# A change to a kernel

A Trainium2 kernel in raw Bass. Each change is traced through the code before it is run; then its result is given, and at the end why.

## The inputs

From the reference program:

~~~python
D_MODEL = 1024
BATCH = 1
SEQ = 1024
DEPTH = 2
DEC_BATCH = 8
DEC_SEQ = 4
PAST_LEN = 256
PAGE_SIZE = 128
NSA_HEADS = 8
NSA_KV_HEADS = 2
HEAD_DIM = 64
NSA_WIDTH = NSA_HEADS * HEAD_DIM
NSA_HG = NSA_HEADS // NSA_KV_HEADS
CMP_BLOCK = 32
CMP_HIDDEN = 2 * HEAD_DIM
SEL_BLOCK = 64
TOP_N = 16
WINDOW = 512
Q_BLOCK = 128
FORCE_BONUS = 1.0e4
ROPE_THETA = 10000.0
SSD_HEADS = 16
SSD_HEAD_DIM = 64
SSD_INNER = SSD_HEADS * SSD_HEAD_DIM
SSD_GROUPS = 2
SSD_STATE = 128
SSD_CONV = 4
SSD_CONV_CH = SSD_INNER + 2 * SSD_GROUPS * SSD_STATE
SSD_CHUNK = 64
GLA_HEADS = 4
GLA_DK = 128
GLA_DV = 256
GLA_KEY_WIDTH = GLA_HEADS * GLA_DK
GLA_VAL_WIDTH = GLA_HEADS * GLA_DV
GLA_GATE_RANK = 16
GLA_TAU = 16.0
GLA_CHUNK = 32
N_EVEN = (DEPTH + 1) // 2
N_ODD = DEPTH // 2
EVEN_SPLIT = [NSA_WIDTH, 3 * NSA_HEADS, 6 * NSA_KV_HEADS * HEAD_DIM, NSA_WIDTH,
              SSD_INNER, SSD_CONV_CH, SSD_HEADS]
EVEN_IN = sum(EVEN_SPLIT)
MIX_EVEN = NSA_WIDTH + SSD_INNER
F32 = jnp.float32
~~~

The reference program's inputs, by name, type and shape:

~~~text
x_prompt: float32 [1, 1024, 1024]
x_sample: float32 [8, 4, 1024]
c_prompt: float32 [1, 1024]
c_sample: float32 [8, 1024]
cache_nsa: float32 [1, 20, 128, 4, 2, 64]
cache_nsa_win: float32 [1, 8, 256, 2, 2, 64]
state_ssd_conv: float32 [1, 8, 3, 1536]
state_ssd: float32 [1, 8, 16, 64, 128]
state_gla: float32 [1, 8, 4, 128, 256]
page_table: int32 [8, 2]
norm_w: float32 [2, 1024]
w_mod: float32 [2, 1024, 3072]
b_mod: float32 [2, 3072]
w_in_even: float32 [1, 1024, 4392]
w_out_even: float32 [1, 1536, 1024]
nsa_cmp_pe: float32 [1, 2, 32, 64]
nsa_cmp_w1: float32 [1, 2, 2048, 128]
nsa_cmp_w2: float32 [1, 2, 128, 64]
ssd_conv_w: float32 [1, 4, 1536]
ssd_conv_b: float32 [1, 1536]
ssd_dt_bias: float32 [1, 16]
ssd_a_log: float32 [1, 16]
ssd_d: float32 [1, 16]
ssd_norm_w: float32 [1, 1024]
w_in_odd: float32 [1, 1024, 3088]
gla_w_gate2: float32 [1, 16, 512]
gla_b_gate: float32 [1, 512]
gla_norm_w: float32 [1, 256]
w_out_odd: float32 [1, 1024, 1024]
final_norm_w: float32 [1024]
~~~

## The kernel

This version passes the check below. Parts that the changes do not touch are left out, as marked.

~~~python
from contextlib import ExitStack
import numpy as np
import concourse.bass as bass
from concourse import mybir
F32 = mybir.dt.float32
F32R = mybir.dt.float32r
BF16 = mybir.dt.bfloat16
I32 = mybir.dt.int32
ALU = mybir.AluOpType
ACT = mybir.ActivationFunctionType
AX = mybir.AxisListType
P = 128
D = 1024
KD = D // P
TP = 1024
DB, DS = 8, 4
TS = DB * DS
T = TP + TS
NTP = TP // P
NT = NTP + 1
PAST = 256
# ... lines 22 to 24 left out
H, G, HD = 8, 2, 64
HG = H // G
CB = 32
NCP = TP // CB
NCS = PAST // CB
WIN = 512
# ... lines 31 to 45 left out
NKEY = TP + DB * PAST
# ... lines 47 to 105 left out
def new_sem(nc, name):
    BLOCK_SEMS.append(nc.alloc_semaphore(name))
    return BLOCK_SEMS[-1]
# ... lines 109 to 116 left out
def mm(nc, out, lhsT, rhs, start, stop):
    return nc.tensor.matmul(out, lhsT, rhs, start=start, stop=stop, skip_group_check=True)
# ... lines 119 to 142 left out
        last = nc.tensor.transpose(e.ps[:, b, at + half * P:at + (half + 1) * P], mrow[:, half, :], e.ident)
# ... lines 144 to 154 left out
def block_load(nc, e, hT):
    with ExitStack() as ctx:
        def sb(name, shape, dt=F32):
            return ctx.enter_context(nc.sbuf_tensor(name, shape, dt))
# ... lines 159 to 164 left out
        consts_in, masks_in, c_in, vec_in = (new_sem(nc, s) for s in ("consts_in", "masks_in", "c_in", "vec_in"))
        x_in = [new_sem(nc, f"x_in{m}") for m in range(NT)]
        wmod_in = [[new_sem(nc, f"w_mod_in{i}{half}") for half in range(2)] for i in range(2)]
        names = ("x_transposed", "h_copied_dve", "h_copied_act", "c_vec_transposed", "c_T_ready", "c_T_zeroed", "mod_done", "mod_rows_ready", "mod_turned", "mod_taken",
                 "x_squared", "x_var", "x_std", "x_scaled", "ss_zeroed")
        xt_done, copied_dve, copied_act, cv_done, c_ready, c_zeroed, mod_done, mod_rows, mod_turned, mod_taken, squared, var_ready, std_ready, scaled, ss_zeroed = \
            (new_sem(nc, s) for s in names)
        BATCHES = ((0, 4), (4, NT))
        with nc.Block() as block:
# ... lines 174 to 190 left out
            def _(pool):
                nc.gpsimd.memset(cT[:, 9 * KD:], 0.0).then_inc(c_zeroed, 1)
                nc.gpsimd.memset(ss[:, :], 1.0).then_inc(ss_zeroed, 1)
                for name, src in (("b_mod", e.b_mod.rearrange("l (f p) -> (l f) p", p=P)),
# ... lines 195 to 201 left out
                    pool.dma_start(vrows[s:t, :], src).then_inc(vec_in, 16)
# ... lines 203 to 299 left out
def load_page(sp, e, A, numbers, i):
    number = sp.value_load(numbers[0:1, i:i + 1], min_val=0, max_val=NPOOL - 1)
    src = e.cache_nsa[0][bass.ds(number, 1), :, :, :, :].rearrange("n t a g d -> (n t) (a g d)")
    sp.dma_start(page_slot(A, i)[:, 0:512], src).then_inc(A.page_in[i % 4], 16)
    sp.dma_start(page_slot(A, i)[:, 512:768], e.cache_nsa_win[0, i // NPG, (i % NPG) * PAGE:(i % NPG + 1) * PAGE].rearrange("t a g d -> t (a g d)")).then_inc(A.page_in[i % 4], 16)
def block_attn_proj(nc, e, hT, A):
    cols = ATTN_COLS
    with ExitStack() as ctx:
        def sb(name, shape, dt=F32):
            return ctx.enter_context(nc.sbuf_tensor(name, shape, dt))
# ... lines 310 to 312 left out
        numbers, pt_in = sb("page_numbers_first", [1, DB * NPG], I32), new_sem(nc, "page_table_first_in")
        t1, t2 = sb("rope_t1", [P, 2, 512]), sb("rope_t2", [P, 2, 512])
        proj_done, q_freed, kv_freed = (new_sem(nc, s) for s in ("attn_proj_done", "q_bank_freed", "kv_bank_freed"))
        rot_mult, rot_done = new_sem(nc, "rope_mult"), new_sem(nc, "rope_done")
        tr_done, tr_act, tr_dve = (new_sem(nc, s) for s in ("attn_transposed", "attn_T_copied_act", "attn_T_copied_dve"))
        rows_out, pe_ready = e.stored["kv_rows"], new_sem(nc, "pe_T_ready")
        samples_modulated, modulated_dve, modulated_act = (new_sem(nc, "h_modulated_" + s) for s in ("samples", "dve", "act"))
        BY_DVE = 5
        def qrot(m):
            return A.cmpT[:, m // 4, TP + (m % 4) * 512:TP + (m % 4 + 1) * 512] if m < NTP else qrot8[:, :]
        part, fold_bank = A.oT[:, 0, 0:1024].rearrange("p (a n) -> p a n", a=2), (7, 6, 7)
        part_ready, fold_done = new_sem(nc, "attn_parts_ready"), new_sem(nc, "attn_parts_folded")
        def bank_freed(eng, g):
# ... lines 326 to 330 left out
            else:
                eng.wait_ge(kv_freed, (c - 1) * NT + x)
        with nc.Block() as block:
            @block.sync
            def _(sp):
# ... lines 336 to 341 left out
                for b in range(DB):
                    sp.dma_start(e.outs[5][0, b, 0:PAST - DS].rearrange("t a g d -> t (a g d)"),
                                 e.cache_nsa_win[0, b, DS:PAST].rearrange("t a g d -> t (a g d)")).then_inc(rows_out, 16)
                sp.wait_ge(proj_done, 2 * NT)
                wv = e.w_in_even[0, :, E_ZA:E_ZB].rearrange("(k p) n -> p k n", p=P)
# ... lines 347 to 363 stand in the diff
                    s, n = cols[c]
                    pe.wait_ge(w_in[c % 2], 16 * (c // 2 + 1))
                    for x in range(NT):
# ... lines 367 to 371 left out
                        for k in range(KD):
# ... lines 373 to 377 left out
                            if x == 0:
                                j = k % 4
                                last = mm(nc, e.ps[32 * j:32 * (j + 1), g % 4, 0:n], hT[:, k, TP:T], w[:, c % 2, k, 0:n], k < 4, k >= 4)
# ... lines 381 to 391 left out
                def turn(i, source):
# ... lines 393 to 397 left out
                    for j in range(4):
                        s = source(m, r, j)
                        b, at = (4 + i % 2, j) if i < NT or j < 2 else (6 + i % 2, j - 2)
# ... lines 401 to 404 left out
                for m in range(NT):
                    pe.wait_ge(rot_done, m + 1)
                    turn(m, lambda m, r, j: qrot(m)[0:r, j * P:(j + 1) * P])
                project(2)
                pe.wait_ge(kv_freed, 2 * NT)
                for m in range(NT):
                    pe.wait_ge(rot_done, 2 * NT + m + 1)
                    turn(NT + m, lambda m, r, j: A.kvrow[0:r, m, (0, 128, 256, 512)[j]:(128, 256, 384, 640)[j]])
            @block.scalar
            def _(act):
# ... lines 415 to 424 left out
                for k in range(BY_DVE, KD):
                    nc.scalar.activation(hT[:, k, 0:TP], hT[:, k, 0:TP], ACT.Identity, scale=e.mod[:, 0, 8 + k, 0:1], bias=e.mod[:, 0, k, 0:1]).then_inc(modulated_act, 1)
                parts(0)
                parts(1)
                for m in range(NT):
                    src, r = projected(1, m), rows(m)
                    nc.scalar.activation(A.gates[0:r, m, :], src[:, 0:24], ACT.Sigmoid)
                    nc.scalar.copy(A.kvrow[0:r, m, 0:384], src[:, 24:408]).then_inc(kv_freed, 1)
                for m in range(NT):
                    act.wait_ge(tr_done, m + 1)
                    r = rows(m)
                    nc.scalar.mul(A.QT[:, :, m * P:m * P + r], e.ps[:, 4 + m % 2, :].rearrange("p (j t) -> p j t", j=4)[:, :, 0:r], SCALE).then_inc(tr_act, 1)
                parts(2)
                for m in range(NT):
                    src = projected(2, m)
                    nc.scalar.copy(A.kvrow[0:rows(m), m, 384:768], src[:, 0:384]).then_inc(kv_freed, 1)
                for m in range(NT):
                    i, r = NT + m, rows(m)
                    act.wait_ge(tr_done, i + 1)
                    at = m * P if m < NTP else NKEY
                    nc.scalar.copy(A.KT[:, :, at:at + r], e.ps[:, 6 + i % 2, 0:256].rearrange("p (j t) -> p j t", j=2)[:, :, 0:r]).then_inc(tr_act, 1)
            @block.vector
            def _(dve):
                n = [0]
                def rotate(src, m, heads):
                    i, r = n[0], rows(m)
                    if i >= 2:
                        dve.wait_ge(rot_done, i - 1)
# ... lines 453 to 468 left out
                for k in range(BY_DVE):
                    nc.vector.tensor_scalar(hT[:, k, 0:TP], hT[:, k, 0:TP], e.mod[:, 0, 8 + k, 0:1], e.mod[:, 0, k, 0:1], ALU.mult, ALU.add).then_inc(modulated_dve, 1)
# ... lines 471 to 482 left out
                for m in range(NT):
                    dve.wait_ge(kv_freed, m + 1)
                    v = A.kvrow[0:rows(m), m, 0:512].rearrange("p (a x) -> p a x", a=2)[:, :, 0:128].rearrange("p a (b d) -> p a b d", b=2)
                    rotate(v, m, (2, 2))
                for m in range(NT):
                    dve.wait_ge(kv_freed, NT + m + 1)
                    rotate(A.kvrow[0:rows(m), m, 512:640].rearrange("p (a b d) -> p a b d", a=1, b=2), m, (1, 2))
                for m in range(NTP):
# ... lines 491 to 493 left out
                    src = e.ps[:, 4 + i % 2, 0:256].rearrange("p (v n c) -> p v n c", v=2, c=CB)
# ... lines 495 to 497 left out
            def _(pool):
                for i in range(3 * NT):
# ... lines 500 to 507 left out
                    else:
                        out = A.kvrow[0:r, m, 512:640].rearrange("p (a b d) -> p a b d", a=1, b=2)
# ... lines 510 to 512 left out
                    nc.gpsimd.tensor_tensor(out, v1, v2, ALU.add).then_inc(rot_done, 1)
    end_block(nc)
Z_GROUPS = [(hh, c) for c in range(len(CHUNKS)) for hh in range(HG)]
# ... lines 516 to 520 left out
        last = mm(nc, e.ps[:, bank, 0:n], A.w_za[:, k, hh * P:(hh + 1) * P], A.hT[:, k, s:s + n], k == 0, k == KD - 1)
# ... lines 522 to 526 left out
def block_past(nc, e, A):
    NP = DB * NPG
    with ExitStack() as ctx:
        def sb(name, shape, dt=F32):
            return ctx.enter_context(nc.sbuf_tensor(name, shape, dt))
        A.pages.append(sb("page_rows", [P, 2, 768]))
# ... lines 533 to 544 stand in the diff
                def load_w1(n):
                    w1v = e.nsa_cmp_w1[0, n // 2].rearrange("(c d) h -> d c h", d=HD)[:, (n % 2) * CB // 2:(n % 2 + 1) * CB // 2, :]
                    for g in range(G):
                        sp.dma_start(w1[g * HD:(g + 1) * HD, n % 2], w1v).then_inc(w1_in[n % 2], 16)
                sp.dma_start(pt[:, :], e.page_table.rearrange("b n -> (b n)").rearrange("(a n) -> a n", a=1)).then_inc(pt_in, 16)
                sp.wait_ge(pt_in, 16)
                for i in range(PAGES_EARLY, NP):
                    if i >= 4:
                        sp.wait_ge(tr_done, i - 3)
                    load_page(sp, e, A, pt, i)
                    if i == 5:
# ... lines 556 to 564 stand in the diff
                    pe.wait_ge(page_in[i % 4], 32 * (i // 4 + 1))
                    if i >= 2:
                        pe.wait_ge(tr_act, i - 1)
                        pe.wait_ge(tr_dve, i - 1)
                    for j in range(4):
                        s = (0, 128, 256, 512)[j]
                        at = j % 2 * P
                        last = nc.tensor.transpose(e.ps[:, i % 2 + 2 * (j // 2), at:at + P], page_slot(A, i)[:, s:s + P], e.ident)
# ... lines 573 to 593 left out
                pe.wait_ge(hid_ready, 2)
                pe.wait_ge(z_taken, Z_EARLY)
                for g in range(G):
                    mm(nc, e.ps[g * HD:(g + 1) * HD, 6, 0:NKEY // CB], w2[:, 0, :], hid[:, 0, g, :], True, True)
                for g in range(G):
                    for h in range(HG):
                        mm(nc, e.ps[h * 32:(h + 1) * 32, 7, g * HD:(g + 1) * HD], hid[:, 1, g, 0:NCP], w2[:, 1, :], True, True)
# ... lines 601 to 607 stand in the diff
                for i in range(NP):
                    act.wait_ge(tr_done, i + 1)
                    nc.scalar.copy(A.KT[:, :, TP + i * P:TP + (i + 1) * P], e.ps[:, 2 + i % 2, 0:256].rearrange("p (j t) -> p j t", j=2)).then_inc(tr_act, 1)
                    if i % 2 == 0 and i:
                        act.wait_ge(z_done, i // 2)
                        z_silu(nc, e, A, i // 2 - 1, 6 + (i // 2 - 1) % 2).then_inc(z_taken, 1)
                act.wait_ge(z_done, Z_EARLY)
                z_silu(nc, e, A, Z_EARLY - 1, 6 + (Z_EARLY - 1) % 2).then_inc(z_taken, 1)
                for v in range(2):
                    act.wait_ge(w1_used, 2 * (v + 1))
# ... lines 618 to 623 stand in the diff
            def _(dve):
                for i in range(NP):
                    dve.wait_ge(tr_done, i + 1)
                    out = A.cmpT[:, :, TP + i * P:TP + (i + 1) * P].rearrange("p v (n c) -> p v n c", c=CB)
# ... lines 628 to 655 stand in the diff
        z_bank = lambda x: 4 * ((x - Z_EARLY) % 2)
        loads = {0: range(0, DB * NPG, 2), 1: range(1, DB * NPG, 2)}
        value_in = (vpast_in, new_sem(nc, "smp_v_past_in_pool"))
        def load_values(eng, which):
            eng.wait_ge(pt_in, 16)
            for i in loads[which]:
                number = eng.value_load(numbers[0:1, i:i + 1], min_val=0, max_val=NPOOL - 1)
                src = e.cache_nsa[0][bass.ds(number, 1), :, :, :, :].rearrange("n t a g d -> (n t) (a g d)")
                eng.dma_start(vpast[:, i, 0:128], src[:, 384:512]).then_inc(value_in[which], 16)
        with nc.Block() as block:
            @block.sync
            def _(sp):
# ... lines 668 to 692 stand in the diff
                        for b in range(4):
                            at = TP + (4 * f + b) * PAST
                            mm(nc, e.ps[32 * b:32 * (b + 1), 4 * f + br, 0:PAST], lrows[:, 32 * b:32 * (b + 1)], A.KT[:, br, at:at + PAST], True, True)
                        mm(nc, e.ps[:, 4 * f + br, PAST:NK], lrows, A.KT[:, br, NKEY:NKEY + TS], True, False)
                        last = mm(nc, e.ps[:, 4 * f + br, PAST:NK], e.identb, e.B["new"][:, f * TS:(f + 1) * TS], False, True)
                    for b in range(4):
                        at = NCP + (4 * f + b) * NCS
                        last = mm(nc, e.ps[32 * b:32 * (b + 1), 4 * f, NK:NK + NCS], lrows[:, 32 * b:32 * (b + 1)], A.kccT[:, at:at + NCS], True, True)
                    last.then_inc(s_done, 1)
                def gate(x):
                    y = x - Z_EARLY
                    pe.wait_ge(p_ready, min(y + 1, 2))
                    if y >= 2:
# ... lines 706 to 711 stand in the diff
                        for j, (s, n) in enumerate(((0, P), (P, P), (PAST, TS))):
                            nc.tensor.transpose(e.ps[0:n, 4 * f + 2 + br, j * P:(j + 1) * P], p[:, f, br, s:s + n], e.ident)
                    nc.tensor.transpose(e.ps[0:NCS, 4 * f + 2, 384:512], pc[:, f, :], e.ident).then_inc(pt_done, 1)
# ... lines 715 to 717 left out
                for f in range(2):
                    pe.wait_ge(pt_ready, f + 1)
                    for b in range(4):
                        mm(nc, e.ps[32 * b:32 * (b + 1), 4 * f + 1, 0:P], pcT[:, f, 32 * b:32 * (b + 1)], A.vcs[:, 4 * f + b, :], True, True)
                    for br in range(2):
                        out = e.ps[:, 4 * f + 1, (br + 1) * P:(br + 2) * P]
                        mm(nc, out, pT[0:TS, f, br, PAST:384], A.kvrow[0:TS, NTP, (384, 640)[br]:(512, 768)[br]], True, False)
# ... lines 725 to 728 left out
                    last.then_inc(o_done, 1)
# ... lines 730 to 732 left out
            def _(act):
                for f in range(2):
                    act.wait_ge(neg_ready, f + 1)
# ... lines 736 to 738 left out
                    nc.scalar.activation(pc[:, f, :], e.ps[:, 4 * f, NK:NK + NCS], ACT.Exp, bias=neg[:, f, 0:1],
                                         accum_out=den[:, f, 0:1]).then_inc(p_ready, 1)
                for x in range(Z_EARLY, len(Z_GROUPS)):
                    act.wait_ge(z_done, x - Z_EARLY + 1)
                    z_silu(nc, e, A, x, z_bank(x)).then_inc(z_taken, 1)
# ... lines 744 to 754 stand in the diff
                    nc.vector.tensor_reduce(mx[:, f, 1:2], e.ps[:, 4 * f, 0:NK], AX.X, ALU.max)
                    link(nc.vector.tensor_reduce(mx[:, f, 2:3], e.ps[:, 4 * f + 1, 0:NK], AX.X, ALU.max))
                    nc.vector.tensor_scalar(neg[:, f, :], mx[:, f, :], -1.0, None, ALU.mult).then_inc(neg_ready, 1)
                for f in range(2):
                    dve.wait_ge(pt_done, f + 1)
                    for br in range(2):
# ... lines 761 to 767 stand in the diff
                    for g in range(G):
                        last = nc.vector.tensor_scalar(coef[:, f, :, g], den[:, f, :], e.F["own"][:, g:g + 1], None, ALU.mult)
                link(last)
                dve.wait_ge(o_done, 2)
                for i in range(3 * G):
                    for f in range(2):
                        br, g = i // G, i % G
                        o = e.ps[:, 4 * f + 1, br * P + g * HD:br * P + (g + 1) * HD]
                        if i == 0:
                            last = nc.vector.tensor_scalar(acc[:, f, :], o, coef[:, f, br, g:g + 1], None, ALU.mult)
                        else:
                            last = nc.vector.scalar_tensor_tensor(acc[:, f, :], o, coef[:, f, br, g:g + 1], acc[:, f, :], ALU.mult, ALU.add)
                        if i == 3 * G - 1:
                            last.then_inc(acc_done, 1)
# ... lines 782 to 786 left out
def heads_together(i):
    return max(1, HG // (i + 1)) if i < 2 else 1
def attention_units():
    units = []
    for i in range(NTP):
        units.append(("cmp", i, 0, 0))
        units += [("att", i, br, hh) for br in range(2) for hh in range(0, HG, heads_together(i))]
# ... lines 794 to 796 left out
def block_attn_prompt(nc, e, A, S):
    units = attention_units()
    at = {(kind, i, br, hh + x): n for n, (kind, i, br, hh) in enumerate(units) for x in range(heads_together(i) if kind == "att" else 1)}
# ... lines 800 to 812 left out
    lows, counts, banks, before, small = [], [], [], [], 0
    for n, (kind, i, br, hh) in enumerate(units):
# ... lines 815 to 856 left out
    with ExitStack() as ctx:
        def sb(name, shape, dt=F32):
            return ctx.enter_context(nc.sbuf_tensor(name, shape, dt))
        p, pT = sb("p_att", [P, 2, G, 1024]), sb("p_T_att", [P, 8, 512])
        scaled, coefT = sb("o_scaled", [P, 2, 3, 512]), sb("coef_T", [P, 2, 512])
        mx, neg = sb("row_max_cmp", [P, 2, H]), A.peT[:, 0:4 * G * HG].rearrange("p (a h) -> p a h", a=4)
        den, coef = sb("den_att", [P, 2, 3, H]), sb("coef_att", [P, 2, 3, H])
        wm, mrow = sb("w_mod_late", [P, KD, 512]), sb("mod_rows_late", [P, 2, P])
        old, old_mask = sb("old_scores", [P, G, P]), sb("old_mask", [P, P])
        old_done, old_taken, old_joined, mask_ready = (new_sem(nc, s) for s in ("old_scores_done", "old_scores_taken", "old_scores_joined", "old_mask_ready"))
        wm_in, gates_saved = new_sem(nc, "w_mod_late_in"), new_sem(nc, "gates_saved")
        o_smp_in = new_sem(nc, "o_samples_in")
        names = ("scores", "neg_ready", "p_ready", "turned", "copied_dve", "copied_act", "pv_done", "coef_ready", "o_scaled", "o_joined")
        s_done, neg_ready, p_ready, t_done, copied_dve, copied_act, pv_done, coef_ready, o_scaled, o_joined = \
            (new_sem(nc, "att_" + s) for s in names)
# ... lines 872 to 879 left out
        def join_columns(n):
            b = banks[n][0][0]
            return e.ps[:, b:b + 2, WIN - P:WIN]
# ... lines 883 to 888 stand in the diff
                for f in range(2):
                    load_w_ssd(sp, e, S, f)
                sp.dma_start(S.w_dt[:, :, 0:SH], e.w_in_even[0, :, E_DT:E_END].rearrange("(k p) n -> p k n", p=P)).then_inc(S.w_dt_in, 16)
# ... lines 892 to 903 left out
            def _(pe):
# ... lines 905 to 913 left out
                def old_scores(n):
                    kind, i, br, hh = units[n]
                    pe.wait_ge(p_ready, heads_done[before[n]])
# ... lines 917 to 920 left out
                def scores(n):
# ... lines 922 to 924 left out
                    elif before[n] is not None:
                        pe.wait_ge(p_ready, heads_done[before[n]])
                    tok = slice(i * P, (i + 1) * P)
                    if joined(n):
# ... lines 929 to 932 left out
                        last.then_inc(s_done, 1)
# ... lines 934 to 963 left out
                    last.then_inc(s_done, 1)
                def turn(n, some):
                    kind, i, br, hh = units[n]
                    pe.wait_ge(p_ready, heads_done[n])
                    for g, s, blocks in some:
                        if g >= 3:
                            wait_copied(pe, g - 3)
                        for x, (b, half) in enumerate(blocks):
                            src = p[:, n % 2, 0, half * P:(half + 1) * P] if kind == "cmp" else p[:, n % 2, half, b * P:(b + 1) * P]
# ... lines 973 to 1037 left out
            def _(act):
                def head_exp(n, g):
                    kind, i, br, hh = units[n]
                    act.wait_ge(neg_ready, heads_done[n] - (0 if kind == "cmp" or g else 1))
                    if kind == "cmp":
                        c = p[:, n % 2, 0, 0:H * NCP]
                        nc.scalar.activation(c, c, ACT.Exp).then_inc(p_ready, 1)
                    else:
# ... lines 1046 to 1051 left out
                        last.then_inc(p_ready, 1)
# ... lines 1053 to 1080 left out
            def _(pool):
# ... lines 1082 to 1084 left out
                for i in range(NTP - 1):
# ... lines 1086 to 1091 left out
                    nc.gpsimd.tensor_tensor(z, z, o.rearrange("p (h t) -> p h t", h=HG), ALU.mult).then_inc(o_joined, 1)
# ... lines 1093 to 1096 left out
            def _(dve):
# ... lines 1098 to 1107 left out
                def head_max(n, g):
# ... lines 1109 to 1111 left out
                    dve.wait_ge(s_done, n + 1)
                    if joined(n) and g == 0:
                        join(n)
                    if kind == "cmp":
# ... lines 1116 to 1119 left out
                        nc.vector.tensor_tensor(p[:, n % 2, 0, 0:H * NCP].rearrange("p (g h n) -> p g h n", g=G, h=HG), sc,
                                                top[:, :, :, None].broadcast_to([P, G, HG, NCP]), ALU.subtract).then_inc(neg_ready, 1)
                    else:
                        nh = together[n]
                        nc.vector.tensor_reduce(neg[:, n % 4, g * nh:(g + 1) * nh], head_scores(n, g).rearrange("p (h n) -> p h n", h=nh), AX.X, ALU.max, negate=True).then_inc(neg_ready, 1)
                def copy_group(grp, n):
                    g, s, blocks = grp
                    dve.wait_ge(t_done, g + 1)
                    if joined(n):
                        part = lambda x: pT[:, s, x * G * P:(x + 1) * G * P].rearrange("p (g t) -> p g t", g=G)
                        src = e.ps[:, 4 + g % 3, 0:G * P].rearrange("p (g t) -> p g t", g=G)
                        link(nc.vector.tensor_tensor(part(0), src, e.F["tri"][:, None, :].broadcast_to([P, G, P]), ALU.mult))
                        nc.vector.tensor_tensor(part(1), src, part(0), ALU.subtract).then_inc(copied_dve, 1)
                        return
                    nc.vector.tensor_copy(pT[:, s, 0:len(blocks) * P], e.ps[:, 4 + g % 3, 0:len(blocks) * P]).then_inc(copied_dve, 1)
                def close(n):
                    i, kind = closes[n]
                    c = coef[:, i % 2, kind, :]
                    dve.wait_ge(p_ready, heads_done[n])
# ... lines 1139 to 1148 left out
                    nc.vector.tensor_tensor(scaled[:, i % 2, kind, :].rearrange("p (h g d) -> p h g d", h=HG, g=G), each(c),
                                            each(A.gates[:, i, kind * H:(kind + 1) * H]), ALU.mult).then_inc(coef_ready, 1)
                def scale(i, kind):
                    q = 3 * i + kind
                    dve.wait_ge(pv_done, at["cmp", i, 0, 0] + 1 if kind == 0 else at["att", i, kind - 1, HG - 1] + 1)
                    wait_copied(dve, closing[i, kind])
                    nc.vector.tensor_tensor(scaled[:, i % 2, kind, :], e.ps[:, 7, :], coefT[:, q % 2, :], ALU.mult).then_inc(o_scaled, 1)
                for n in range(-1, len(units)):
# ... lines 1157 to 1171 left out
                    if n == SAMPLES_AT:
                        dve.wait_ge(t_done, sample_group + 1)
                        z = A.oT[:, :, TP:T]
                        nc.vector.tensor_tensor(z, e.ps[:, 4 + sample_group % 3, 0:HG * TS].rearrange("p (h t) -> p h t", h=HG), z, ALU.mult).then_inc(copied_dve, 1)
# ... lines 1176 to 1190 left out
def block_ssd_proj(nc, e, hT, S):
    NF = len(SSD_COLS)
    with ExitStack() as ctx:
        def sb(name, shape, dt=F32):
            return ctx.enter_context(nc.sbuf_tensor(name, shape, dt))
# ... lines 1196 to 1201 left out
        raw, raws, acc = sb("xbc_raw", [P, 2, 3 + TP]), sb("xbc_raw_samples", [P, 2, DB, 3 + DS]), sb("conv_acc", [P, 2, T])
        prevT, cv = sb("conv_state_T", [P, KC, DB * 3]), sb("conv_last", [P, KC, 27])
        w_in, prev_in = S.w_in, new_sem(nc, "conv_state_in")
        names = ("zeroed", "prev_done", "prev_ready", "proj_done", "taken", "conv_done", "act_done", "kept", "cv_turned", "cv_copied", "dt_done", "abs_ready", "dt_act",
                 "w_high", "w_rest", "h_high", "h_rest", "dt_parts", "dt_parts_ready")
        zeroed, prev_done, prev_ready, proj_done, taken, conv_done, act_done, kept, cv_turned, cv_copied, dt_done, abs_ready, dt_act, \
            w_high, w_rest, h_high, h_rest, part_done, part_ready = (new_sem(nc, "conv_" + s) for s in names)
# ... lines 1209 to 1381 left out
def block_ssd_scan(nc, e, S):
# ... lines 1383 to 1388 left out
    with ExitStack() as ctx:
        def sb(name, shape, dt=F32):
            return ctx.enter_context(nc.sbuf_tensor(name, shape, dt))
# ... lines 1392 to 1431 left out
        before = {}
        for n, ui in enumerate(order):
            before[ui] = [[x for x in order[:n] if b in uses[x]][-1] for b in uses[ui] if any(b in uses[x] for x in order[:n])]
        with nc.Block() as block:
# ... lines 1436 to 1581 left out
            def _(act):
# ... lines 1583 to 1594 left out
                def gate_rows(i):
# ... lines 1596 to 1795 left out
def block_out_rows(nc, e, name, W, mix, K, l, by_head, h2):
    with ExitStack() as ctx:
        def sb(suffix, shape, dt=F32):
            return ctx.enter_context(nc.sbuf_tensor(f"{name}_{suffix}", shape, dt))
# ... lines 1800 to 1806 left out
        sem = lambda s: new_sem(nc, f"{name}_{s}")
# ... lines 1808 to 1812 left out
        saved = [sem(f"saved{i}") for i in range(3)] if h2 is not None else [e.stored[f"y{i}"] for i in range(2)]
        parts = [(0, by_head), (by_head, K)] if by_head else [(0, K)]
        tok = lambda m: slice(m * P, m * P + rows(m))
        with nc.Block() as block:
            @block.sync
            def _(sp):
                def load_x(m):
                    src = x_rows(e, m) if l == 0 else e.x_save[m * P:m * P + rows(m), :]
                    sp.dma_start(x[0:rows(m), m % 3, :], src).then_inc(x_in[m % 3], 16)
# ... lines 1822 to 1840 left out
                for m in range(NT):
# ... lines 1842 to 1845 left out
                    else:
                        sp.wait_ge(normed, m + 1)
                        dst = e.outs[0][0, m * P:(m + 1) * P, :] if m < NTP else e.outs[1].rearrange("b t d -> (b t) d")
                        sp.dma_start(dst, y[0:r, m % 2, :]).then_inc(saved[m % 2], 16)
# ... lines 1850 to 1949 left out
            def _(dve):
# ... lines 1951 to 1957 left out
                def put(m):
# ... lines 1959 to 1963 left out
                    else:
                        hs = sample_view(h2[:, :, TP:T])
                        for i in range(2):
                            src = e.ps[:, b + i, :].rearrange("p (j t) -> p j t", j=4)[:, :, 0:TS].rearrange("p j (b t) -> p j b t", t=DS)
# ... lines 1968 to 2010 left out
def layer_even(nc, e, hT):
    e.g_save = nc.dram_tensor("gates_save", [TS, 3 * H], F32, kind="Internal").ap()
    e.o_save = nc.dram_tensor("o_save", [TS, H * HD], F32, kind="Internal").ap()
    early = ExitStack()
    A = Env()
    with nc.sbuf_tensor("w_z_a", [P, KD, 512], F32, side="right") as A.w_za:
        pass
    A.w_za_in, A.page_in = nc.alloc_semaphore("w_z_a_in"), [nc.alloc_semaphore(f"page_in{i}") for i in range(4)]
# ... lines 2019 to 2021 left out
    e.rope_in = nc.alloc_semaphore("rope_in")
    block_load(nc, e, hT)
    with nc.sbuf_tensor("o_T", [P, 4, T], F32) as oT:
        A.hT, A.oT = hT, oT
        with ExitStack() as ctx:
            def sb(name, shape, dt=F32):
                return ctx.enter_context(nc.sbuf_tensor(name, shape, dt))
            A.kvrow, A.QT = sb("kv_rows", [P, NT, 768]), sb("q_T", [P, HG, T])
            A.KT, A.gates = sb("k_T", [P, 2, NKEY + TS]), sb("gates", [P, NT, 3 * H])
            A.peT, A.kccT = sb("pe_T", [P, 2 * CB]), sb("k_cmp_T", [P, NKEY // CB])
            with nc.sbuf_tensor("page_rows_first", [P, PAGES_EARLY, 768], F32) as first:
                A.pages = [first]
            A.o_smp = sb("o_samples", [TS, H * HD])
            A.vcd = sb("v_cmp_diag", [P, G, HG * HD])
# ... lines 2036 to 2041 stand in the diff
                early.close()
                early.enter_context(nc.sbuf_tensor("w_z_a_held", [P, KD, 512], F32, side="right"))
                block_past(nc, e, A)
# ... lines 2045 to 2049 left out
            S.w_in = [nc.alloc_semaphore(f"w_ssd_in{i}") for i in range(2)]
            block_attn_prompt(nc, e, A, S)
        early.close()
        S.w_rest = early.enter_context(nc.sbuf_tensor("w_ssd_rest", [P, 2, KD, P], F32R, side="right"))
        with ExitStack() as ctx:
            def sb(name, shape, dt=F32):
                return ctx.enter_context(nc.sbuf_tensor(name, shape, dt))
            S.convT = sb("conv_T", [P, KC, T])
            S.xd, S.dta = sb("dt", [P, NT, SH]), sb("dt_a", [P, NT, SH])
            with ExitStack() as scratch:
                S.scratch = [scratch.enter_context(nc.sbuf_tensor(name, shape, F32)) for name, shape in
                             (("conv_state_rows", [DB * 3, CCH]), ("dt_parts", [P, T]),
                              ("softplus_1", [P, NT, SH]), ("softplus_2", [P, NT, SH]), ("softplus_3", [P, NT, SH]), ("exp_a_log", [P, SH]))]
            with nc.sbuf_tensor("silu_z_T", [P, 8, T], F32) as S.zT:
# ... lines 2064 to 2076 left out
def block_gla_proj(nc, e, h2, Q):
# ... lines 2078 to 2080 left out
    with ExitStack() as ctx:
        def sb(name, shape, dt=F32):
            return ctx.enter_context(nc.sbuf_tensor(name, shape, dt))
        def pair(i):
            with nc.sbuf_tensor(f"w_qk{i}", [P, KD, P], F32) as raw:
# ... lines 2086 to 2088 left out
        A, E = sb("gate_sums", [P, 2, T]), sb("gate_tmp", [P, 2, T])
# ... lines 2090 to 2094 left out
        sem = lambda s: new_sem(nc, "gla_" + s)
        v_in, q_in = [[sem(f"w_v_in{i}{j}") for j in range(2)] for i in range(2)], [sem("w_qk_in0"), sem("w_qk_in1")]
        v_rest_first = sem("w_v_rest_first")
        g_in, g_zeroed, scan_ready = sem("w_gate2_in"), sem("gate_weights_zeroed"), sem("scan_mask_ready")
# ... lines 2099 to 2103 left out
        with nc.Block() as block:
            @block.sync
            def _(sp):
# ... lines 2107 to 2115 left out
                for j in range(4):
                    sp.dma_start(wg2[32 * j:32 * j + 16, :], e.gla_w_gate2[0]).then_inc(g_in, 16)
# ... lines 2118 to 2130 left out
            def _(pe):
# ... lines 2132 to 2136 left out
                def gates(h):
                    if h == 0:
                        pe.wait_ge(g_in, 64)
# ... lines 2140 to 2280 left out
            def _(pool):
# ... lines 2282 to 2294 left out
                nc.gpsimd.memset(scan[:, TP::DS], 0.0).then_inc(scan_ready, 1)
# ... lines 2296 to 2300 left out
            def _(dve):
                link = make_link(dve, e.dve_step, e.dve_n)
                def rest_h(m):
                    dve.wait_ge(glr_done, (m * P + rows(m) - 1) // (T // 3) + 1)
# ... lines 2305 to 2324 left out
                def take(n, c):
                    (j, h), (s, w), g = ORDER[n], CHUNKS[c], 3 * n + c
                    src = e.ps[:, g % 5, 0:w]
                    dve.wait_ge(qk_done, g + 1)
                    dve.wait_ge(exp_ready, 3 * h + 1 + 2 * j)
                    if j == 0:
                        nc.vector.scalar_tensor_tensor(Q.QK[:, 0, h, s:s + w], src, LK ** -0.5, E[:, h % 2, s:s + w], ALU.mult, ALU.mult).then_inc(qk_taken, 1)
                    else:
                        nc.vector.tensor_tensor(Q.QK[:, 1, h, s:s + w], src, A[:, h % 2, s:s + w], ALU.mult)
                        nc.vector.tensor_tensor(Q.KH[:, h, s:s + w], src, Q.KH[:, h, s:s + w], ALU.mult).then_inc(qk_taken, 1)
# ... lines 2335 to 2368 left out
def block_gla_scan(nc, e, h2, Q):
    NC = P // LC
    NS = 2 * NC
    with ExitStack() as ctx:
        def sb(name, shape, dt=F32):
            return ctx.enter_context(nc.sbuf_tensor(name, shape, dt))
        att, kr = sb("att", [P, 2, LH, P]), sb("k_hat_rows", [P, 2, LH, P])
        S = Q.S
# ... lines 2377 to 2379 left out
        zeroed, att_done, att_ready, kr_ready, r_done, r_taken, upd_done, s_ready, inter_done, sq_done, var_ready, std_ready, o_gated, yT_done, yT_taken = \
            (sem(s) for s in ("zeroed", "att", "att_ready", "kr_ready", "r", "r_taken", "upd", "state_ready", "inter", "squared", "var", "std", "o_gated", "yT", "yT_taken"))
# ... lines 2382 to 2387 left out
            (sems(s) for s in ("zeroed", "r", "r_taken", "turned", "att_ready", "km", "qm", "upd", "inter", "new", "squared", "var", "std", "gated", "yT"))
# ... lines 2389 to 2677 left out
def build(nc, a, outs):
# ... lines 2679 to 2688 left out
    e.outs = outs
    e.x_save = nc.dram_tensor("x_save", [T, D], F32, kind="Internal").ap()
    e.gate_save = nc.dram_tensor("gate_save", [2, 9, D], F32, kind="Internal").ap()
    with ExitStack() as ctx:
        def sb(name, shape, dt=F32):
            return ctx.enter_context(nc.sbuf_tensor(name, shape, dt))
        e.ps = ctx.enter_context(nc.psum_tensor("banks", [P, 8, 512], F32))
# ... lines 2696 to 2709 left out
        e.stored = {n: nc.alloc_semaphore("stored_" + n) for n in ("kv_rows", "conv", "ssd_state", "ssd_states0", "ssd_states1",
# ... lines 2711 to 2733 left out
def kernel(**inputs):
# ... lines 2735 to 2737 left out
    arrays, args, outs = {}, {}, []
    given = {name: np.ascontiguousarray(inputs[name]) for name in _INS}
    for name, v in {**given, **shape_constants()}.items():
        arrays[f"in_{name}_dram"] = v
        args[name] = nc.dram_tensor(f"in_{name}_dram", v.shape, mybir.dt.from_np(v.dtype), kind="ExternalInput").ap()
    for i, shape in enumerate(_OUTS):
        outs.append(nc.dram_tensor(f"out_{i}_dram", shape, F32, kind="ExternalOutput").ap())
# ... lines 2745 to 2747 left out
~~~

## The check

Each version is built for the chip and then run in the instruction-level simulator with its race detector on. The run must end, and the outputs must be finite and agree with the reference within bounds. A version can fail by a data race, a semaphore race, a deadlock, NaN or inf, wrong values, a read of memory that it has not written, or a refusal by the build. The simulator fills memory that was never written with NaN and refuses most reads of bytes that still belong to an earlier tile.

## Change 1, to the kernel above

~~~diff
--- before.py
+++ after.py
@@ -347,17 +347,8 @@
                 for hh in range(HG):
                     for g in range(G):
                         sp.dma_start(A.w_za[:, :, hh * P + g * HD:hh * P + (g + 1) * HD], wv[:, :, (g * HG + hh) * HD:(g * HG + hh + 1) * HD]).then_inc(A.w_za_in, 16)
-                sp.wait_ge(rot_done, 3 * NT)
-                sp.wait_ge(kv_freed, 2 * NT)
-                kv = A.kvrow
-                sp.dma_start(e.outs[2][0, 0].rearrange("(m p) a g d -> p m (a g d)", p=P), kv[:, 0:NTP, 0:512]).then_inc(rows_out, 16)
-                sp.dma_start(e.outs[3][0].rearrange("b t a g d -> (b t) (a g d)"), kv[0:TS, NTP, 0:512]).then_inc(rows_out, 16)
-                sp.dma_start(e.outs[4][0, 0].rearrange("(m p) a g d -> p m (a g d)", p=P),
-                             kv[:, NTP - WIN // P:NTP, 512:768]).then_inc(rows_out, 16)
-                for b in range(DB):
-                    sp.dma_start(e.outs[5][0, b, PAST - DS:PAST].rearrange("t a g d -> t (a g d)"),
-                                 kv[b * DS:(b + 1) * DS, NTP, 512:768]).then_inc(rows_out, 16)
-                sp.dma_start(e.g_save, A.gates[0:TS, NTP, :]).then_inc(rows_out, 16)
+                sp.wait_ge(kv_freed, NT)
+                sp.dma_start(e.g_save, A.gates[0:TS, NTP, :]).then_inc(A.g_saved, 16)
             @block.tensor
             def _(pe):
                 def project(c):
@@ -533,12 +524,13 @@
         w1, w2 = sb("cmp_w1", [P, 2, CB // 2, 2 * HD]), sb("cmp_w2", [P, 2, HD])
         hid = sb("cmp_hidden", [P, 2, G, NKEY // CB])
         pt = sb("page_numbers", [1, NP], I32)
+        A.QS, A.grow = sb("q_block_diagonal", [P, DB, G, HG * DS]), sb("gate_rows", [P, 2, 3])
         pt_in, w2_in = new_sem(nc, "page_table_in"), new_sem(nc, "cmp_w2_in")
         w1_in, w1_used = [new_sem(nc, f"cmp_w1_in{i}") for i in range(2)], new_sem(nc, "cmp_w1_used")
         page_in, w_za_in = A.page_in, A.w_za_in
         z_done, z_taken = (new_sem(nc, s) for s in ("z_a_done", "z_a_taken"))
         tr_done, tr_act, tr_dve = (new_sem(nc, s) for s in ("page_transposed", "page_T_copied_act", "page_T_copied_dve"))
-        hid_ready, cmp_done, zeroed = (new_sem(nc, s) for s in ("cmp_hidden_ready", "cmp_done", "v_cmp_zeroed"))
+        hid_ready, cmp_done, zeroed, q_zeroed = (new_sem(nc, s) for s in ("cmp_hidden_ready", "cmp_done", "v_cmp_zeroed", "q_zeroed"))
         with nc.Block() as block:
             @block.sync
             def _(sp):
@@ -556,9 +548,23 @@
                         load_w1(0)
                         load_w1(1)
                         sp.dma_start(w2[:, :, :], e.nsa_cmp_w2[0].rearrange("v h d -> h v d")).then_inc(w2_in, 16)
+                kv, rows_out = A.kvrow, e.stored["kv_rows"]
+                sp.wait_ge(A.g_saved, 16)
+                for f in range(2):
+                    for br in range(3):
+                        for b in range(4):
+                            src = e.g_save.rearrange("(b t) (a h) -> b a h t", t=DS, a=3)[4 * f + b, br].rearrange("h (t x) -> h t x", x=1)
+                            sp.dma_start(A.grow[32 * b:32 * (b + 1), f, br:br + 1], src, allow_slow_non_contiguous=True).then_inc(A.g_in, 16)
                 for n in range(2, 4):
                     sp.wait_ge(w1_used, n - 1)
                     load_w1(n)
+                sp.dma_start(e.outs[2][0, 0].rearrange("(m p) a g d -> p m (a g d)", p=P), kv[:, 0:NTP, 0:512]).then_inc(rows_out, 16)
+                sp.dma_start(e.outs[3][0].rearrange("b t a g d -> (b t) (a g d)"), kv[0:TS, NTP, 0:512]).then_inc(rows_out, 16)
+                sp.dma_start(e.outs[4][0, 0].rearrange("(m p) a g d -> p m (a g d)", p=P),
+                             kv[:, NTP - WIN // P:NTP, 512:768]).then_inc(rows_out, 16)
+                for b in range(DB):
+                    sp.dma_start(e.outs[5][0, b, PAST - DS:PAST].rearrange("t a g d -> t (a g d)"),
+                                 kv[b * DS:(b + 1) * DS, NTP, 512:768]).then_inc(rows_out, 16)
             @block.tensor
             def _(pe):
                 for i in range(NP):
@@ -601,7 +607,7 @@
                 for b in range(DB):
                     for g in range(G):
                         at = (b % 4) * P + g * HD
-                        last = mm(nc, e.ps[0:NCS, b // 4, at:at + HD], hid[:, 1, g, NCP + b * NCS:NCP + (b + 1) * NCS], w2[:, 1, :], True, True)
+                        last = mm(nc, e.ps[0:NCS, 2 + b // 4, at:at + HD], hid[:, 1, g, NCP + b * NCS:NCP + (b + 1) * NCS], w2[:, 1, :], True, True)
                 last.then_inc(cmp_done, 1)
             @block.scalar
             def _(act):
@@ -618,6 +624,7 @@
                     nc.scalar.activation(hid[:, v, :, :], e.ps[:, 2 + 2 * v:4 + 2 * v, 0:NKEY // CB], ACT.Silu).then_inc(hid_ready, 1)
             @block.gpsimd
             def _(pool):
+                nc.gpsimd.memset(A.QS[:, :, :, :], 0.0).then_inc(q_zeroed, 1)
                 pool.wait_ge(tr_done, NP)
                 nc.gpsimd.memset(A.vcd[:, :, :], 0.0).then_inc(zeroed, 1)
             @block.vector
@@ -628,28 +635,27 @@
                     src = e.ps[:, i % 2, 0:256].rearrange("p (v n c) -> p v n c", v=2, c=CB)
                     nc.vector.tensor_tensor(out, src, A.peT[:, :].rearrange("p (v c) -> p v c", v=2)[:, :, None, :].broadcast_to([P, 2, 4, CB]),
                                             ALU.add).then_inc(tr_dve, 1)
+                dve.wait_ge(q_zeroed, 1)
+                for g in range(G):
+                    nc.vector.tensor_copy(A.QS[g * HD:(g + 1) * HD, :, g, :].rearrange("p b (h t) -> p b h t", t=DS),
+                                          A.QT[g * HD:(g + 1) * HD, :, TP:T].rearrange("p h (b t) -> p b h t", t=DS))
+                dve.wait_ge(zeroed, 1)
                 dve.wait_ge(cmp_done, 1)
-                dve.wait_ge(zeroed, 1)
                 nc.vector.tensor_copy(A.kccT[:, :], e.ps[:, 6, 0:NKEY // CB])
-                for h in range(HG):
-                    nc.vector.tensor_copy(A.vcd[h * 32:(h + 1) * 32, :, h * HD:(h + 1) * HD],
-                                          e.ps[h * 32:(h + 1) * 32, 7, 0:128].rearrange("p (g d) -> p g d", g=G))
-                nc.vector.tensor_copy(A.vcs[:, 0:4, :], e.ps[0:NCS, 0, :].rearrange("p (b d) -> p b d", b=4))
-                nc.vector.tensor_copy(A.vcs[:, 4:8, :], e.ps[0:NCS, 1, :].rearrange("p (b d) -> p b d", b=4))
     end_block(nc)
 def block_attn_samples(nc, e, A):
     NK = PAST + TS
     with ExitStack() as ctx:
         def sb(name, shape, dt=F32):
             return ctx.enter_context(nc.sbuf_tensor(name, shape, dt))
-        QS = sb("q_block_diagonal", [P, DB, G, HG * DS])
+        QS = A.QS
         p, pc = sb("p_samples", [P, 2, 2, NK]), sb("p_cmp_samples", [P, 2, NCS])
         pT, pcT = sb("p_T_samples", [P, 2, 2, 384]), sb("p_cmp_T_samples", [NCS, 2, P])
         mx, neg, den = sb("row_max_samples", [P, 2, 3]), sb("neg_max_samples", [P, 2, 3]), sb("den_samples", [P, 2, 3])
-        grow, coef = sb("gate_rows", [P, 2, 3]), sb("coef_samples", [P, 2, 3, G])
+        grow, coef = A.grow, sb("coef_samples", [P, 2, 3, G])
         acc = sb("acc_samples", [P, 2, HD])
-        zeroed, q_ready, s_done, neg_ready, p_ready = (new_sem(nc, "smp_" + s) for s in ("q_zeroed", "q_ready", "scores", "neg_max", "p_ready"))
-        pt_done, pt_ready, o_done, acc_done, g_in, o_out = (new_sem(nc, "smp_" + s) for s in ("p_turned", "p_T_ready", "o_done", "acc", "gates_in", "o_saved"))
+        s_done, neg_ready, p_ready, v_cmp_taken = (new_sem(nc, "smp_" + s) for s in ("scores", "neg_max", "p_ready", "v_cmp_taken"))
+        pt_done, pt_ready, o_done, acc_done = (new_sem(nc, "smp_" + s) for s in ("p_turned", "p_T_ready", "o_done", "acc"))
         pt_in, vpast_in, z_done, z_taken = (new_sem(nc, "smp_" + s) for s in ("page_table_in", "v_past_in", "z_a_done", "z_a_taken"))
         acc_step = new_sem(nc, "smp_acc_step")
         vpast, numbers = sb("v_past", [P, DB * NPG, 256]), sb("page_numbers_v", [1, DB * NPG], I32)
@@ -668,25 +674,17 @@
                 sp.dma_start(numbers[:, :], e.page_table.rearrange("b n -> (b n)").rearrange("(a n) -> a n", a=1)).then_inc(pt_in, 16)
                 sp.dma_start(vpast[:, :, 128:256], e.cache_nsa_win[0].rearrange("b (n p) a g d -> p (b n) a (g d)", p=P)[:, :, 1, :]).then_inc(vpast_in, 16)
                 load_values(sp, 0)
-                sp.wait_ge(e.stored["kv_rows"], 16 * (2 * DB + 4))
-                for f in range(2):
-                    for br in range(3):
-                        for b in range(4):
-                            src = e.g_save.rearrange("(b t) (a h) -> b a h t", t=DS, a=3)[4 * f + b, br].rearrange("h (t x) -> h t x", x=1)
-                            sp.dma_start(grow[32 * b:32 * (b + 1), f, br:br + 1], src, allow_slow_non_contiguous=True).then_inc(g_in, 16)
+                sp.wait_ge(e.stored["kv_rows"], 16 * (2 * DB + 3))
                 for f in range(2):
                     sp.wait_ge(acc_done, f + 1)
                     for b in range(4):
                         dst = e.o_save.rearrange("(b t) (h d) -> b h t d", t=DS, d=HD)[4 * f + b]
-                        sp.dma_start(dst, acc[32 * b:32 * (b + 1), f, :]).then_inc(o_out, 16)
-                sp.wait_ge(o_out, 16 * DB)
+                        sp.dma_start(dst, acc[32 * b:32 * (b + 1), f, :]).then_inc(A.o_saved, 16)
             @block.gpsimd
             def _(pool):
-                nc.gpsimd.memset(QS[:, :, :, :], 0.0).then_inc(zeroed, 1)
                 load_values(pool, 1)
             @block.tensor
             def _(pe):
-                pe.wait_ge(q_ready, 1)
                 for f in range(2):
                     lrows = QS[:, 4 * f:4 * f + 4, :, :].rearrange("p b g r -> p (b g r)")
                     for br in range(2):
@@ -706,6 +704,7 @@
                         pe.wait_ge(z_taken, y - 1)
                     z_product(nc, e, A, x, z_bank(x)).then_inc(z_done, 1)
                 gate(Z_EARLY)
+                pe.wait_ge(v_cmp_taken, 1)
                 for f in range(2):
                     pe.wait_ge(p_ready, f + 1)
                     for br in range(2):
@@ -744,11 +743,12 @@
             @block.vector
             def _(dve):
                 link = make_link(dve, e.dve_step, e.dve_n)
-                dve.wait_ge(zeroed, 1)
-                for g in range(G):
-                    last = nc.vector.tensor_copy(QS[g * HD:(g + 1) * HD, :, g, :].rearrange("p b (h t) -> p b h t", t=DS),
-                                                 A.QT[g * HD:(g + 1) * HD, :, TP:T].rearrange("p h (b t) -> p b h t", t=DS))
-                last.then_inc(q_ready, 1)
+                for h in range(HG):
+                    nc.vector.tensor_copy(A.vcd[h * 32:(h + 1) * 32, :, h * HD:(h + 1) * HD],
+                                          e.ps[h * 32:(h + 1) * 32, 7, 0:128].rearrange("p (g d) -> p g d", g=G))
+                for x in range(2):
+                    last = nc.vector.tensor_copy(A.vcs[:, 4 * x:4 * x + 4, :], e.ps[0:NCS, 2 + x, :].rearrange("p (b d) -> p b d", b=4))
+                last.then_inc(v_cmp_taken, 1)
                 for f in range(2):
                     dve.wait_ge(s_done, f + 1)
                     nc.vector.tensor_reduce(mx[:, f, 0:1], e.ps[:, 4 * f, NK:NK + NCS], AX.X, ALU.max)
@@ -761,7 +761,7 @@
                         nc.vector.tensor_copy(pT[:, f, br, 0:PAST], e.ps[:, 4 * f + 2 + br, 0:PAST])
                         nc.vector.tensor_copy(pT[0:TS, f, br, PAST:384], e.ps[0:TS, 4 * f + 2 + br, PAST:384])
                     nc.vector.tensor_copy(pcT[:, f, :], e.ps[0:NCS, 4 * f + 2, 384:512]).then_inc(pt_ready, 1)
-                dve.wait_ge(g_in, 16 * 24)
+                dve.wait_ge(A.g_in, 16 * 24)
                 link(nc.vector.reciprocal(den[:, :, :], den[:, :, :]))
                 link(nc.vector.tensor_tensor(den[:, :, :], den[:, :, :], grow[:, :, :], ALU.mult))
                 for f in range(2):
@@ -883,6 +883,7 @@
         with nc.Block() as block:
             @block.sync
             def _(sp):
+                sp.wait_ge(A.o_saved, 16 * DB)
                 for g in range(G):
                     dst = A.o_smp[:, :].rearrange("p (h g d) -> p h g d", h=HG, g=G)[:, :, g, :]
                     sp.dma_start(dst, e.o_save[:, g * HG * HD:(g + 1) * HG * HD].rearrange("t (h d) -> t h d", d=HD)).then_inc(o_smp_in, 16)
@@ -2036,6 +2037,7 @@
             with nc.sbuf_tensor("w_dt", [P, KD, 32], F32) as A.w_dt:
                 A.w_dt_zeroed, A.w_dt_in = nc.alloc_semaphore("w_dt_zeroed"), nc.alloc_semaphore("w_dt_in")
             A.vcs = sb("v_cmp_samples", [NCS, DB, P])
+            A.g_saved, A.g_in, A.o_saved = (nc.alloc_semaphore(s) for s in ("gates_saved_samples", "gate_rows_in", "o_samples_saved"))
             with nc.sbuf_tensor("cmp_in_T", [P, 2, NKEY], F32) as cmpT:
                 A.cmpT = cmpT
                 block_attn_proj(nc, e, hT, A)
~~~

### Trace

1. Hunks in order.
   - Projection block, sync: the `kvrow` stores and their two waits go. The `g_save` store stays behind `kv_freed >= NT` and now counts on `A.g_saved`.
   - `block_past` head: `A.QS`, `A.grow` and `q_zeroed` are new.
   - `block_past` sync: 24 `grow` loads on `A.g_in`, then the `kvrow` stores on `rows_out`.
   - `block_past` PE: sample V results move from banks 0, 1 to banks 2, 3.
   - `block_past` Pool: memset of `A.QS`.
   - `block_past` DVE: the QS copies arrive; the `vcd` and `vcs` copies leave.
   - `block_attn_samples`: it uses `A.QS` and `A.grow`, the `kv_rows` count becomes `2 * DB + 3`, and `q_ready` and `o_out` go. `v_cmp_taken` comes, and `acc` stores count on `A.o_saved`.
   - `block_attn_prompt` sync: waits `A.o_saved` for `16 * DB`.
   - `layer_even`: three persistent semaphores.

2. The `g_save` store. ACT does, per m, `activation(A.gates[0:r, m, :] ...)` and then `copy(...).then_inc(kv_freed, 1)`. The ninth increment belongs to the copy after the m = 8 sigmoid. The Trainium skill says ScalarE's queue is strict FIFO, and the bank-freed protocol already rests on this increment following both reads. The store reads only m = `NTP` = 8, so NT = 9 is the right count.

3. The `kvrow` stores now sit in `block_past`. Do they still follow the rotation? PE in the projection block waits `rot_done, 2 * NT + m + 1`, up to 27 = 3·NT, before its last transposes, and `kv_freed, 2 * NT`. Every writer of `kvrow` is thus observed before the block ends. No printed line of `block_past` or the samples block writes `kvrow`.

4. Count of `rows_out`. The projection block issues DB = 8; `block_past` issues 1 + 1 + 1 + 8 = 11. The total is 19 = 2·8 + 3, value 304, which equals the new wait. All waited increments are full 16s and no partial threshold is used. Any further wait on this semaphore in `build` is in lines left out.

5. `grow`. SP waits `A.g_saved, 16` and then issues 2·3·4 = 24 DMAs, so `A.g_in` reaches 384 = `16 * 24`, the DVE wait. Each source is 8 heads × 4 tokens = 32 elements into 32 partitions. The loads come after the page loop, whose waits are on PE only, so no cycle forms.

6. QS content. Pool memset increments `q_zeroed`; DVE waits it, then writes both diagonal halves from `A.QT`. ACT wrote `A.QT` in the projection block. In this block DVE has first passed `tr_done` 16, and PE reached that only behind `tr_act`, which ACT increments after its earlier work. PE reads QS in the samples block with `q_ready` gone, and reads `A.kccT` too. The order is now the boundary between two `nc.Block()`s plus `end_block`. Scratch such as `page_rows` is released and reused across the same boundary, and its semaphores are recycled there, so it has to complete engine work.

7. QS storage. `sb` belongs to `block_past`'s `ExitStack`, so QS and `grow` are released before the samples block uses them. Does that block allocate over them? Per-partition offsets from `block_past`'s base: `page_rows` 6144, `w1` 16384, `w2` 512, `hid` 2·2·96·4 = 1536, `pt` 64. QS therefore starts at 24640 and takes 1024 bytes, with `grow` after it. The samples block takes `p` 4160, `pc` 64, `pT` 6144, `pcT` 1024, small ones about 160, `acc` 512, `vpast` 16·256·4 = 16384 and `numbers` 64, about 28.5 KB.
   With the same base, `vpast` (about 12064 to 28448) would cover QS. With `cmpT` (2·3072·4 = 24576) already released, the base is lower by that much, QS lies at 49216, and nothing reaches it. The call to `block_attn_samples` is in lines left out.

8. What the printed lines say on that. `A.vcs`, whose only printed reader is the samples block, is placed outside and just before `with nc.sbuf_tensor("cmp_in_T", ...)`. So is `A.kccT`. No printed line of the samples block reads `cmpT`. That placement only makes sense if the samples run after `cmpT` is gone. The kernel also uses released tensors deliberately elsewhere (`page_rows_first`, `w_z_a`). The overlap stays a possibility, not a finding.

9. Banks in `block_past`. PE writes banks 2 and 3 after `hid_ready, 2`. ACT read banks 2:4 for v = 0 and 4:6 for v = 1 before those increments, so banks 2 and 3 are free. Banks 6 and 7 keep their `z_taken, Z_EARLY` guard.

10. Banks in the samples block. DVE first reads bank 7 and then 2 and 3. PE meanwhile writes scores to `4 * f + br`, that is 0, 1, 4, 5; `z_bank` gives 0 or 4. The first writes into 2, 3, 6, 7 are the transposes, placed after `pe.wait_ge(v_cmp_taken, 1)`. DVE queue order puts the bank 7 reads before that increment. The skill's rule on bank collisions is met: no two engines share a bank here.

11. Deadlock check. DVE copies need nothing from this block, then `s_done`. PE scores need nothing, `gate` needs `p_ready`, which follows `neg_ready`. No loop. `vcd` was zeroed behind `zeroed`, which DVE still waits in `block_past`, and `vcs` is copied before `pt_ready`, ahead of its readers.

12. The `acc` stores outlive the block. `A.o_saved` is waited only by SP in the prompt block, while `acc` is released. Who may write those bytes? `acc` sits near offset 11552. With the prompt block at the same base, `p` covers 0 to 16384, and the bytes are `p[:, 1, 0, 840:968]`. A `cmp` unit touches columns 0:256. Units i = 0 and 1 hold 4·128 and 2·256 = 512 columns, and i = 5 at most 768. Column 840 is first reached near i = 6, late in the block.

13. By that time SP's wait precedes its weight and `o_smp` loads, on whose semaphores other engines can wait, which would chain the write behind `o_saved`. `SAMPLES_AT` and those waits are in lines left out, as are any allocations made before the prompt block. The race is possible but not shown. Reading `e.o_save` itself is closed by `sp.wait_ge(A.o_saved, 16 * DB)`: 2·4 stores give 128.

14. Weighing. Counts, banks and producers all close. Two storage questions remain: QS and `grow` under `vpast` (steps 7, 8), where printed placement argues for safety, and `acc` in flight at the prompt block's start (steps 12, 13), which would be a data race. The riskiest new access with a printed closure is the DVE read of banks 2, 3 and 7, closed by `pe.wait_ge(v_cmp_taken, 1)`. The forecast is a pass, with a data race as the main alternative.

Verdict before the run: it passes the check (chance of passing: 69 in 100).

### Result

The version failed with a data race.

~~~text
RaceCondition: Single-core race (core 0)
WRITE(p_att) without proper synchronization with prior op READ(acc_samples) that updates o_samples_saved to 80, but this WRITE only waited on o_samples_saved >= 0 since its last clear or decrement (16 increments before that are not counted). The prior op is SDMA packets on HWDGE queue of SP (qSPDynamicHW) engines 0,1,2,3,4,5,6,7 (#132 on engine 0).
Prior Instruction I-2160 :  SP DMACopy wait:S[smp_acc]>=2 out=[dt.float32@o_save_set+8192:[[64, 8], [512, 4], [1, 64]]] in=[dt.float32@acc_samples_set+64:[[128, 32], [1, 1], [1, 64]]] queue=qSPDynamicHW mode=Copy oob_is_err=True cce_op=AluOpType.bypass single_packet=False ant_dge_precooked=False  update:S[o_samples_saved]+=16
Current Instruction I-4960 : ACT Activation wait:S[att_neg_ready]>=3 out=[dt.float32@p_att_set+3072:[[4096, 128], [1, 128]], dt.float32@den_att_set+12:[[48, 128], [1, 1]]] in=[dt.float32@banks_set+1536:[[4096, 128], [1, 128]], dt.float32@pe_T_set+12:[[64, 128], [1, 1]], 1, 0] func=ActivationFunctionType.Exp 
~~~

## Trying a fix

Step 12 found it, but `p` takes 4608 bytes and row g = 1 was omitted. The READ at 80 is the fifth store, f = 1 (`acc` element 64), near bytes 12256:12512. ACT writes `p_att` from element 3072, byte 12288. ACT needs its own `A.o_saved` wait; SP's does not order it.

~~~diff
--- before.py
+++ after.py
@@ -1038,4 +1038,5 @@
             @block.scalar
             def _(act):
+                act.wait_ge(A.o_saved, 16 * DB)
                 def head_exp(n, g):
                     kind, i, br, hh = units[n]
~~~

The eight stores give exactly 128, so ACT writes no `p` before every read of `acc` has ended. DVE's `cmp` write stops at column 256 of row g = 0 and misses the bytes, which lie near elements 3000:3128. SP issued all stores in the preceding block, so the wait cannot close a cycle. The semaphore is persistent and outside `BLOCK_SEMS`. A different base, or a left-out wait on the lowered `kv_rows` total, is the remaining risk. Chance of passing: 86 in 100.

The patched version passed the check.

The pass confirms that ordering ACT behind all eight stores removes the reported race, and the check found no second fault; the patched version was not run on a chip. It cures the fault, keeps the change's later wait, and gives up ACT's overlap with stores still in flight, even for the first `cmp` exp, which misses those bytes. A wait in the `else` branch of `head_exp` is another place, not tried.

## Why change 1 failed

Rule, from the Trainium skill's DMA page: only the full completion count shows that a DMA has finished, and so that an engine may write its source bytes. Before the change, `sp.wait_ge(o_out, 16 * DB)` held the samples block open until then.

A chip has the same missing order: a late store could write softmax values into `o_save`. How often was not run.

The trace in hindsight. Step 12 saw the hazard but misplaced it. It took `acc`'s offset from step 7's list, which has "`p` 4160", where 2·2·288·4 = 4608. The sum is 4608 + 64 + 6144 + 1024 = 11840, plus 3·24 + 48 = 120: `acc` at about 11960 unpadded, with its f = 1 half at 12216 to 12472. So the overlap is not "`p[:, 1, 0, 840:968]`": it starts near column 942 of g = 0 and runs on into g = 1 from column 0, which the second unit writes, long before i = 6. The printed shapes give this if the prompt block starts at the samples block's base, as step 12 assumed; the lines between the two blocks are left out, but the message, with its write at `p_att` element 3072, bears it out.

Step 13 then leaned on the lateness and on waits that might chain to `o_saved`; those would serve loads, while the printed wait of `head_exp` is for `neg_ready` alone. Step 6 credited the block boundary with completing engine work; the removed wait was needed precisely because DMA stores are not that.

Step 7's wrong `p` also shifts `vpast`, which starts near 12472, and the total, which is about 28920. Its doubt over QS and `grow` is no fault: the patched version keeps both where the change put them.

To carry over. When a change moves the wait for a DMA out of the block that owns its source buffer, add up the buffer's offset from exact shapes. Then find every later write over those bytes, by an engine or a DMA, and see that each is ordered after the reads, since a wait on one queue orders only what follows from it.
